# A change to a kernel

A Trainium2 kernel in Tile. Each change is traced through the code before it is run; then its result is given, and at the end why.

## The inputs

From the reference program:

~~~python
D_MODEL = 2048
BATCH = 1
SEQ = 512
DEPTH = 2
EPS = 1e-6
POOL_WINDOWS = (2, 4, 8, 16)
POOL_GROUPS = len(POOL_WINDOWS)
POOL_WIDTH = D_MODEL // 2
POOL_GC = POOL_WIDTH // POOL_GROUPS
DSA_HEADS = 16
DSA_HEAD_DIM = 64
DSA_WIDTH = DSA_HEADS * DSA_HEAD_DIM
IDX_HEADS = 16
IDX_DIM = 64
DSA_MAX_TOPK = 256
Q_BLOCK = 128
SWA_Q_HEADS = 32
SWA_KV_HEADS = 4
SWA_HEAD_DIM = 64
SWA_WIDTH = SWA_Q_HEADS * SWA_HEAD_DIM
WINDOW = 128
NUM_BUCKETS = 32
MAX_DISTANCE = 1024
BIAS_HEADS = 32
EVEN_SPLITS = (POOL_WIDTH, POOL_WIDTH,
               DSA_WIDTH, DSA_HEAD_DIM, DSA_HEAD_DIM,
               DSA_WIDTH,
               IDX_HEADS * IDX_DIM, IDX_DIM, IDX_HEADS)
EVEN_IN = sum(EVEN_SPLITS)
EVEN_OUT_IN = POOL_WIDTH + DSA_WIDTH
ODD_SPLITS = (SWA_WIDTH, SWA_KV_HEADS * SWA_HEAD_DIM, SWA_KV_HEADS * SWA_HEAD_DIM, SWA_WIDTH)
ODD_IN = sum(ODD_SPLITS)
kernel_name = "hybrid_pool_dsa_swa_sink_block"
_drawn_inputs = setup_inputs
def setup_inputs(seed: int = 0) -> dict:
    key = jax.random.key(seed)
    ks = jax.random.split(key, 16)
    n_even = (DEPTH + 1) // 2
    n_odd = DEPTH // 2
    nrm = jax.random.normal
    f32 = jnp.float32
    return {
        "x": nrm(ks[0], (BATCH, SEQ, D_MODEL), f32),
        "rel_bias": 0.5 * nrm(ks[1], (NUM_BUCKETS, BIAS_HEADS), f32),
        "even_norm": 1.0 + 0.02 * nrm(ks[2], (n_even, D_MODEL), f32),
        "even_w_in": nrm(ks[3], (n_even, D_MODEL, EVEN_IN), f32) * D_MODEL ** -0.5,
        "even_pool_w": nrm(ks[4], (n_even, POOL_GROUPS, POOL_GC, POOL_GC), f32) * POOL_GC ** -0.5,
        "even_pool_scale": 1.0 + 0.02 * nrm(ks[5], (n_even, POOL_WIDTH), f32),
        "even_q_gain": 1.0 + 0.02 * nrm(ks[6], (n_even, DSA_HEAD_DIM), f32),
        "even_k_gain": 1.0 + 0.02 * nrm(ks[7], (n_even, DSA_HEAD_DIM), f32),
        "even_w_out": nrm(ks[8], (n_even, EVEN_OUT_IN, D_MODEL), f32) * EVEN_OUT_IN ** -0.5,
        "odd_norm": 1.0 + 0.02 * nrm(ks[9], (n_odd, D_MODEL), f32),
        "odd_w_in": nrm(ks[10], (n_odd, D_MODEL, ODD_IN), f32) * D_MODEL ** -0.5,
        "odd_q_gain": 1.0 + 0.02 * nrm(ks[11], (n_odd, SWA_HEAD_DIM), f32),
        "odd_k_gain": 1.0 + 0.02 * nrm(ks[12], (n_odd, SWA_HEAD_DIM), f32),
        "odd_sinks": nrm(ks[13], (n_odd, SWA_Q_HEADS), f32),
        "odd_w_out": nrm(ks[14], (n_odd, SWA_WIDTH, D_MODEL), f32) * SWA_WIDTH ** -0.5,
    }
def setup_inputs(seed=0):
    import zlib
    import numpy as np
    out = dict(_drawn_inputs(seed))
    spreads = {}
    factors = {'even_norm': 4.275,
     'even_pool_scale': 7.772,
     'even_q_gain': 8.0,
     'even_k_gain': 8.0,
     'odd_norm': 8.0,
     'odd_q_gain': 8.0,
     'odd_k_gain': 8.0,
     'odd_sinks': 43.528}
    for name, (base, spread) in spreads.items():
        noise = np.random.default_rng([zlib.crc32(name.encode()), seed]).standard_normal(out[name].shape)
        drawn = base * np.exp(spread * noise) if base else spread * noise
        out[name] = jnp.asarray(drawn.astype(out[name].dtype))
    for name, factor in factors.items():
        out[name] = (out[name] * factor).astype(out[name].dtype)
    return out
~~~

## The kernel

This version passes the check below.

~~~python
import math
from contextlib import ExitStack
import numpy as np
import concourse.bass as bass
import concourse.tile as tile
from concourse import mybir
from concourse.masks import make_identity
from concourse._compat import with_exitstack
F32 = mybir.dt.float32
F32R = mybir.dt.float32r
BF16 = mybir.dt.bfloat16
AF = mybir.ActivationFunctionType
OP = mybir.AluOpType
AX = mybir.AxisListType
P = 128
T = 512
D = 2048
NK = D // P
NT = T // P
EPS = 1e-6
NEG = -1e30
TAKEN = -3e38
TOPK = 128
POOL_W = (2, 4, 8, 16)
E_IN = 5328
O_IN = 4608
P_IN, P_GATE, DQ, DK, D_GATE, IQ, IK = 0, 1024, 2048, 3072, 3200, 4224, 5248
OQ, OK, OG = 0, 2048, 2560
@with_exitstack
def trunk(ctx, tc, x, rel_bias, even_norm, even_w_in, even_pool_w, even_pool_scale, even_q_gain,
          even_k_gain, even_w_out, odd_norm, odd_w_in, odd_q_gain, odd_k_gain, odd_sinks,
          odd_w_out, onehot0, onehot1, out):
    nc = tc.nc
    V, S, G, PE = nc.vector, nc.scalar, nc.gpsimd, nc.tensor
    cst = ctx.enter_context(tc.tile_pool(name="cst", bufs=1))
    sb = ctx.enter_context(tc.tile_pool(name="sb", bufs=2))
    ps = ctx.enter_context(tc.tile_pool(name="ps", bufs=1, space=bass.MemoryType.PSUM))
    dr = ctx.enter_context(tc.tile_pool(name="dr", bufs=1, space=bass.MemoryType.DRAM))
    ctx.enter_context(tc.manual_schedule())
    def bank(tag):
        return ps.tile([P, 512], F32, tag=tag, name=f"ps_{tag}", bufs=2)
    def s2k():
        return sb.tile([P, 512], F32, tag="s2", name="s2", bufs=4)
    def pt():
        return sb.tile([P, 512], F32R, tag="pt", name="pt", bufs=4)
    def ap(a, off, pat):
        return bass.AP(tensor=a.tensor, offset=a.offset + off, ap=pat)
    def rd(t):
        return t.bitcast(F32)
    x2 = x.rearrange("b t d -> (b t) d")
    o2 = out.rearrange("b t d -> (b t) d")
    w_in0 = even_w_in.rearrange("l k c -> (l k) c")
    w_in1 = odd_w_in.rearrange("l k c -> (l k) c")
    w_out0 = even_w_out.rearrange("l k c -> (l k) c")
    w_out1 = odd_w_out.rearrange("l k c -> (l k) c")
    RAW, HALVES, AHEAD = 3, 6, 4
    loads, raws, parts = [], {}, {}
    done = {"load": 0, "split": 0}
    def plan(views):
        loads.append(views)
        return 2 * len(loads) - 2
    def load_to(n):
        while done["load"] < min(n, len(loads)):
            i = done["load"]
            raw = sb.tile([P, 1024], F32, tag="wr", name="wr", bufs=RAW)
            for view, src in loads[i]:
                if src is None:
                    G.memset(view(raw), 0.0)
                else:
                    nc.sync.dma_start(out=view(raw), in_=src)
            raws[i] = raw
            done["load"] += 1
    def split_to(n):
        while done["split"] < min(n, 2 * len(loads)):
            i = done["split"]
            load_to(i // 2 + 1)
            raw = raws[i // 2][:, i % 2 * 512:i % 2 * 512 + 512]
            hi = sb.tile([P, 512], F32R, tag="wh", name="wh", bufs=HALVES)
            lo = sb.tile([P, 512], F32R, tag="wl", name="wl", bufs=HALVES)
            S.copy(hi, raw)
            later(1, lambda i=i, raw=raw, hi=hi, lo=lo: low_part(i, raw, hi, lo), ("w", i))
            parts[i] = (hi, lo)
            done["split"] += 1
    def low_part(i, raw, hi, lo):
        V.tensor_tensor(out=lo, in0=raw, in1=rd(hi), op=OP.subtract)
        if i % 2:
            load_to(i // 2 + 1 + RAW)
    def plan_cols(w, ncols, c0, k0):
        return plan([(lambda r: r.rearrange("p (k c) -> p k c", k=8),
                      ap(w, k0 * P * ncols + c0, [[ncols, P], [P * ncols, 8], [1, P]]))])
    def plan_rows(w, ncols, c0, k0):
        return plan([(lambda r: r.rearrange("p (k c) -> p k c", k=2),
                      ap(w, k0 * P * ncols + c0, [[ncols, P], [P * ncols, 2], [1, 512]]))])
    def view(n, k):
        split_to(n + 1)
        flush(("w", n))
        return [t.rearrange("p (k c) -> p k c", k=k) for t in parts[n]]
    def mm3(o, wh, wl, xh, xl, start, stop):
        PE.matmul(o, wh, xh, start=start, stop=False)
        PE.matmul(o, wh, xl, start=False, stop=False)
        PE.matmul(o, wl, xh, start=False, stop=stop)
    queue, deferred = [], []
    count = {"queued": 0, "done": 0}
    def col_job(acts, w, ncols, c0, finish, hook=None, t0=0):
        us = [plan_cols(w, ncols, c0, k0) for k0 in (0, 8)]
        def run():
            acc = bank("acc")
            for k in range(NK):
                u = us[k // 8] + k % 8 // 4
                hi, lo = view(u, 4)
                a = acts[k]
                flush(("split", id(a)))
                mm3(acc[:, :T - t0], hi[:, k % 4, :], lo[:, k % 4, :], a[:, 0, t0:], a[:, 1, t0:], k == 0, k == NK - 1)
                if k % 4 == 0:
                    split_to(u + 1 + AHEAD)
                if hook:
                    hook(k)
                if k == NK - 1:
                    finish(acc)
                yield
        queue.append(run())
        count["queued"] += NK
    def row_job(acts, w, ncols, c0, banks, finish, hook=None):
        us = [plan_rows(w, ncols, c0, k0) for k0 in range(0, NK, 2)]
        def run():
            acc = [bank(t) for t in banks]
            for k in range(NK):
                n = us[k // 2] + k % 2
                u = view(n, 1)
                split_to(n + 1 + AHEAD)
                a = acts[k]
                flush(("split", id(a)))
                for i in range(NT):
                    for n, (xx, ww) in enumerate(((0, 0), (1, 0), (0, 1))):
                        PE.matmul(acc[i], a[:, xx, i * P:(i + 1) * P], u[ww][:, 0, :],
                                  start=(k == 0 and n == 0), stop=(k == NK - 1 and n == 2))
                    if hook and i == 0:
                        hook(k)
                    if k == NK - 1:
                        finish(acc, i)
                    yield
        queue.append(run())
        count["queued"] += NT * NK
    def tick():
        for d in deferred:
            d[0] -= 1
        while deferred and deferred[0][0] <= 0:
            deferred.pop(0)[2]()
    def pump(n):
        while n > 0 and queue:
            if next(queue[0], "end") == "end":
                queue.pop(0)
                continue
            n -= 1
            count["done"] += 1
            tick()
    def pump_to(n):
        pump(n - count["done"])
    def later(n, f, tag=None):
        at = next((i for i, d in enumerate(deferred) if d[0] > n), len(deferred))
        deferred.insert(at, [n, tag, f])
    def flush(tag=None):
        while True:
            at = next((i for i, d in enumerate(deferred) if tag is None or d[1] == tag), None)
            if at is None:
                return
            deferred.pop(at)[2]()
    xs = {}
    for c in range(4):
        for i in range(NT):
            xs[i, c] = sb.tile([P, 512], F32, tag="y", name="xs", bufs=16)
    def load_x(c, c0=0, c1=512):
        for i in range(NT):
            nc.sync.dma_start(out=xs[i, c][:, c0:c1], in_=x2[i * P:(i + 1) * P, c * 512 + c0:c * 512 + c1])
    def small_unit(k0, n=4):
        v4 = lambda r: r.rearrange("p (k c) -> p k c", k=4)
        views = [(lambda r: v4(r)[:, :, 208:256], None)]
        for j in range(0, 4, n):
            for a, b, c in ((0, 128, DK), (128, 208, IK)):
                views.append((lambda r, j=j, a=a, b=b: v4(r)[:, j:j + n, a:b],
                              ap(w_in0, (k0 + j) * P * E_IN + c, [[E_IN, P], [P * E_IN, n], [1, b - a]])))
        return plan(views)
    small_us, iq_us = {}, {}
    small_us[0] = small_unit(0, 2)
    iq_us[0, 0] = plan([(lambda r, j=j: r.rearrange("p (k c) -> p k c", k=8)[:, j:j + 4, :],
                         ap(w_in0, j * P * E_IN + IQ, [[E_IN, P], [P * E_IN, 4], [1, P]])) for j in (0, 4)])
    small_us[1] = small_unit(4)
    small_us[2] = small_unit(8)
    iq_us[0, 1] = plan_cols(w_in0, E_IN, IQ, 8)
    small_us[3] = small_unit(12)
    x_first = {}
    def load_first(k, queue):
        x_first[k] = s2k()
        queue.dma_start(out=x_first[k].rearrange("p (i c) -> p i c", i=NT),
                          in_=ap(x2, k * P, [[D, P], [P * D, NT], [1, P]]))
    vrow = sb.tile([P, 512], F32, tag="gt", name="vrow", bufs=2)[0:40, 0:P]
    nc.scalar.dma_start(out=vrow[0:NK], in_=ap(even_norm, 0, [[P, NK], [1, P]]))
    load_first(0, nc.sync)
    load_first(1, nc.scalar)
    load_to(2)
    load_x(0, 256, 512)
    load_to(3)
    load_x(0, 0, 256)
    load_x(1)
    ident = cst.tile([P, P], F32, name="ident")
    make_identity(nc, ident)
    flip = cst.tile([P, P], F32, name="flip")
    G.memset(flip, 0.0)
    G.affine_select(out=flip, in_=flip, compare_op=OP.not_equal, fill=1.0, base=1 - P, pattern=[[1, P]],
                    channel_multiplier=1)
    vecs = cst.tile([P, 40], F32, name="vecs")
    gain0, gain1, pscale = vecs[:, 0:16], vecs[:, 16:32], vecs[:, 32:40]
    qg0 = cst.tile([P, 1], F32, name="qg0")
    qg1 = cst.tile([P, 1], F32, name="qg1")
    kg0 = cst.tile([P, 64], F32, name="kg0")
    kg1 = cst.tile([P, 64], F32, name="kg1")
    sinks = cst.tile([P, 32], F32, name="sinks")
    relb = cst.tile([33, 32], F32, name="relb")
    for r0, n, src in ((16, NK, odd_norm), (32, 8, even_pool_scale)):
        nc.scalar.dma_start(out=vrow[r0:r0 + n], in_=ap(src, 0, [[P, n], [1, P]]))
    warm = cst.tile([P, 1], F32, name="warm")
    G.memset(warm, 0.0)
    S.activation(warm, warm, AF.Tanh)
    def load_constants():
        for h in range(2):
            nc.sync.dma_start(out=qg0[h * 64:(h + 1) * 64], in_=ap(even_q_gain, 0, [[1, 64], [1, 1]]))
            nc.sync.dma_start(out=qg1[h * 64:(h + 1) * 64], in_=ap(odd_q_gain, 0, [[1, 64], [1, 1]]))
        nc.sync.dma_start(out=kg0, in_=ap(even_k_gain, 0, [[0, P], [1, 64]]))
        nc.sync.dma_start(out=kg1, in_=ap(odd_k_gain, 0, [[0, P], [1, 64]]))
        nc.sync.dma_start(out=sinks, in_=ap(odd_sinks, 0, [[0, P], [1, 32]]))
        nc.sync.dma_start(out=relb[0:32, :], in_=rel_bias)
    mhalf = cst.tile([P, 32], F32, name="mhalf")
    G.memset(mhalf, -0.5)
    halves = cst.tile([P, 2], BF16, name="halves")
    G.memset(halves, 0.0)
    G.memset(halves[0:64, 0:1], 1.0)
    G.memset(halves[64:128, 1:2], 1.0)
    G.memset(relb, 1.0)
    cinv = cst.tile([P, 4, 16], F32, name="cinv")
    cnt = cst.tile([P, 16], F32, name="cnt")
    G.iota(cnt, pattern=[[1, 16]], base=1, channel_multiplier=0, allow_small_or_imprecise_dtypes=True)
    for g, w in enumerate(POOL_W):
        V.tensor_scalar(out=cinv[:, g, :], in0=cnt, scalar1=float(w), scalar2=None, op0=OP.min)
    V.reciprocal(out=cinv, in_=cinv)
    def rsqrt(v, n, name):
        r = cst.tile([P, n], F32, name=name + "r", tag="rs_r", bufs=2)
        u = cst.tile([P, n], F32, name=name + "u", tag="rs_u", bufs=2)
        G.tensor_tensor(out=r, in0=v, in1=mhalf[:, :n], op=OP.pow)
        G.tensor_tensor(out=u, in0=r, in1=v, op=OP.mult)
        G.tensor_tensor(out=u, in0=u, in1=r, op=OP.mult)
        G.tensor_scalar(out=u, in0=u, scalar1=-0.5, scalar2=1.5, op0=OP.mult, op1=OP.add)
        o = cst.tile([P, n], F32, name=name, tag="rs_o", bufs=4)
        G.tensor_tensor(out=o, in0=r, in1=u, op=OP.mult)
        return o
    def head_scale(ss, rstd, rstd2, shape, extra, name):
        n = shape[0] * shape[1]
        v = cst.tile([P, n], F32, name=name + "v", tag="rs_v", bufs=2)
        v3 = v.rearrange("p (a b) -> p a b", a=shape[0])
        V.tensor_tensor(out=v3, in0=ss, in1=rstd2[:, :, None].to_broadcast([P, shape[0], shape[1]]),
                        op=OP.mult)
        G.tensor_scalar(out=v, in0=v, scalar1=1.0 / 64, scalar2=EPS, op0=OP.mult, op1=OP.add)
        r = rsqrt(v, n, name)
        o = cst.tile([P, n], F32, name=name + "o", tag="hs_o", bufs=4)
        o3 = o.rearrange("p (a b) -> p a b", a=shape[0])
        G.tensor_tensor(out=o3, in0=r.rearrange("p (a b) -> p a b", a=shape[0]),
                        in1=rstd[:, :, None].to_broadcast([P, shape[0], shape[1]]), op=OP.mult)
        if extra != 1.0:
            G.tensor_scalar(out=o, in0=o, scalar1=extra, scalar2=None, op0=OP.mult)
        return o3
    def token_scales(ssq, name):
        v = cst.tile([P, NT], F32, name=name + "v")
        V.tensor_scalar(out=v, in0=ssq, scalar1=1.0 / D, scalar2=EPS, op0=OP.mult, op1=OP.add)
        r = rsqrt(v, NT, name)
        rstd = cst.tile([P, NT], F32, name=name + "rstd")
        rstd2 = cst.tile([P, NT], F32, name=name + "rstd2")
        rh = cst.tile([P, NT], F32, name=name + "rh")
        G.tensor_copy(out=rstd, in_=r)
        G.tensor_tensor(out=rstd2, in0=rstd, in1=rstd, op=OP.mult)
        G.tensor_scalar(out=rh, in0=rstd, scalar1=0.5, scalar2=None, op0=OP.mult)
        R = cst.tile([P, 512], F32, tag="R", name=name + "R", bufs=1)
        back = [cst.tile([P, NT], F32, name=name + n) for n in ("back", "back2")]
        def spread(tag):
            b = bank(tag)
            for i in range(NT):
                PE.matmul(b[:, i * P:(i + 1) * P], rh[:, i:i + 1].to_broadcast([P, P]), ident,
                          start=True, stop=True)
            S.copy(R, b)
            b = bank(tag)
            PE.matmul(b[:, 0:NT], flip, rstd, start=True, stop=True)
            V.tensor_copy(out=back[0], in_=b[:, 0:NT])
            V.tensor_tensor(out=back[1], in0=back[0], in1=back[0], op=OP.mult)
        return rstd, rstd2, R, spread, back
    def rev(v):
        return v.rearrange("p (b q) -> p b q", q=P)[:, :, ::-1]
    def fwd(v):
        return v.rearrange("p (b q) -> p b q", q=P)
    def stack(src, t0, n, scale=None, then=None):
        q = sb.tile([P, 2, 512], F32R, tag="qS", name="qS", bufs=3)
        half = [(slice(h * 64, h * 64 + 64), slice(64 - h * 64, 128 - h * 64)) for h in range(2)]
        for h, (a, o) in enumerate(half):
            if scale is None:
                S.copy(rev(q[a, h, :n]), fwd(src[a, t0:t0 + n]))
            else:
                S.activation(rev(q[a, h, :n]), fwd(src[a, t0:t0 + n]), AF.Copy, scale=scale[a, 0:1])
        def low():
            for h, (a, o) in enumerate(half):
                if scale is None:
                    V.tensor_tensor(out=rev(q[o, h, :n]), in0=fwd(src[a, t0:t0 + n]),
                                    in1=rev(rd(q[a, h, :n])), op=OP.subtract)
                else:
                    V.scalar_tensor_tensor(out=rev(q[o, h, :n]), in0=fwd(src[a, t0:t0 + n]),
                                           scalar=scale[a, 0:1], in1=rev(rd(q[a, h, :n])),
                                           op0=OP.mult, op1=OP.subtract)
            if then:
                then(q)
        later(2, low)
        return q
    def silu(src, R, then):
        u = s2k()
        t = sb.tile([P, 512], F32, tag="gt", name="gt", bufs=2)
        V.tensor_tensor(out=u, in0=src, in1=R, op=OP.mult)
        later(2, lambda: S.activation(t, u, AF.Tanh))
        def last():
            V.scalar_tensor_tensor(out=t, in0=t, scalar=1.0, in1=u, op0=OP.add, op1=OP.mult)
            then(t)
        later(4, last)
    y = {}
    def y_tile(k):
        y[k] = sb.tile([P, 512], F32, tag="y", name="y", bufs=16)
        return y[k]
    def split_tile(src, name):
        a = sb.tile([P, 2, 512], F32R, tag="h", name=name, bufs=16)
        S.copy(a[:, 0, :], src)
        later(2, lambda: V.tensor_tensor(out=a[:, 1, :], in0=src, in1=rd(a[:, 0, :]), op=OP.subtract),
              ("split", id(a)))
        return a
    D_EXP, D_SUM, D_NORM = (4, 5), 8, 11
    W_LG, W_V0, W_V1 = 0.67, 0.1, 0.8
    class Pair:
        def __init__(self, pool, nb, off, units, width, fill, products, vals, sink=None, yk=0):
            self.pool, self.off, self.units, self.width = pool, off, units, width
            self.fill, self.products, self.vals, self.sink, self.yk = fill, products, vals, sink, yk
            self.L, self.ob = [], {}
        def start(self):
            for h in range(2):
                l = self.pool.tile([P, self.off[-1]], F32, tag="L", name="L", bufs=4)
                self.L.append(l)
            self.fill(self.L)
        def logits(self, h, q, rq, grow):
            l = self.L[h]
            nmx = cst.tile([P, NT], F32, tag="nmx", name="nmx", bufs=4)
            ss = cst.tile([P, NT], F32, tag="ss", name="ss", bufs=4)
            rs = cst.tile([P, NT], F32, tag="rs", name="rs", bufs=4)
            es = cst.tile([P, NT], F32, tag="es", name="es", bufs=4)
            def total():
                if self.sink is not None:
                    V.tensor_tensor(out=ss, in0=ss, in1=es, op=OP.add)
                V.reciprocal(out=rs, in_=ss)
            def norm():
                for b in range(NT):
                    lb = l[:, self.off[b]:self.off[b + 1]]
                    S.activation(lb, lb, AF.Copy, scale=rs[:, b:b + 1])
            for step in self.products:
                s = bank("S")
                for b, dst, n, k0, kn, kt in step:
                    for part in range(2):
                        PE.matmul(s[:, dst:dst + kn], q[:, h, b * P:(b + 1) * P], kt()[:, part, k0:k0 + kn],
                                  start=part == 0, stop=part == 1)
                for b, dst, n, k0, kn, kt in step:
                    lb = l[:, self.off[b]:self.off[b + 1]]
                    V.scalar_tensor_tensor(out=lb, in0=s[:, dst:dst + n], scalar=rq[:, b, h:h + 1],
                                           in1=grow(h, b, lb), op0=OP.mult, op1=OP.add)
                b0, b1 = step[0][0], step[-1][0] + 1
                m = nmx[:, b0:b1]
                if b1 - b0 == 1:
                    V.reduce_max(out=m, in_=l[:, self.off[b0]:self.off[b1]], axis=AX.X, negate=self.sink is None)
                else:
                    V.reduce_max(out=m, in_=l[:, self.off[b0]:self.off[b1]].rearrange("p (b n) -> p b n", b=b1 - b0),
                                 axis=AX.X, negate=self.sink is None)
                if self.sink is not None:
                    V.tensor_scalar(out=m, in0=m, scalar1=self.sink(h), scalar2=-1.0, op0=OP.max, op1=OP.mult)
                def exps(b0=b0, b1=b1, last=step is self.products[-1]):
                    for b in range(b0, b1):
                        lb = l[:, self.off[b]:self.off[b + 1]]
                        S.activation(lb, lb, AF.Exp, bias=nmx[:, b:b + 1], scale=1.0, accum_out=ss[:, b:b + 1])
                    if last and self.sink is not None:
                        S.activation(es, nmx, AF.Exp, bias=self.sink(h), scale=1.0)
                later(D_EXP[self.sink is not None], exps, self)
                if step is self.products[-1]:
                    later(D_SUM, total, self)
                    later(D_NORM, norm, self)
                yield
        def values(self):
            flush(self)
            self.yt = y_tile(self.yk)
            us = self.units
            waiting = []
            for n0 in range(0, len(us), 2):
                grp = us[n0:n0 + 2]
                tb = bank("T")
                for n, u in enumerate(grp):
                    for h in range(2):
                        PE.transpose(tb[:, (2 * n + h) * P:(2 * n + h + 1) * P], self.L[h][:, u[1]:u[1] + P], ident)
                w = 256 * len(grp)
                hi, lo = pt(), pt()
                def parted(w=w, hi=hi, lo=lo, tb=tb):
                    S.copy(hi[:, :w], tb[:, :w])
                    V.tensor_tensor(out=lo[:, :w], in0=tb[:, :w], in1=rd(hi[:, :w]), op=OP.subtract)
                later(1, parted, (self, n0))
                waiting.append((n0, grp, hi, lo))
                yield
                if len(waiting) == 2:
                    self.products_of(*waiting.pop(0))
                    yield
            while waiting:
                self.products_of(*waiting.pop(0))
                yield
        def products_of(self, n0, grp, hi, lo):
            flush((self, n0))
            for n, u in enumerate(grp):
                half = u[0] // 2
                if half not in self.ob:
                    self.ob[half] = bank("O")
                o = self.ob[half][:, u[0] % 2 * 256:u[0] % 2 * 256 + 256]
                for part in range(2):
                    PE.matmul(o, self.vals(u[2]), (hi, lo)[part][:, n * 256:(n + 1) * 256],
                              start=u[3] and part == 0, stop=u[4] and part == 1)
                if u[4] and u[0] % 2 == 1:
                    self.combine(half)
        def combine(self, half):
            o4 = self.ob[half].rearrange("p (b h q) -> p b h q", b=2, h=2)
            t = sb.tile([P, 2, P], F32, tag="ot", name="ot", bufs=2)
            yv = rev(self.yt[:, half * 256:(half + 1) * 256])
            def copies():
                S.copy(t[0:64], o4[64:128, :, 0, :])
                S.copy(t[64:128], o4[0:64, :, 1, :])
            def adds():
                V.tensor_tensor(out=yv[0:64], in0=o4[0:64, :, 0, :], in1=t[0:64], op=OP.add)
                V.tensor_tensor(out=yv[64:128], in0=o4[64:128, :, 1, :], in1=t[64:128], op=OP.add)
            later(1, copies, (self, "y"))
            later(2, adds, (self, "y"))
    def q_job(acts, w, ncols, c0, gain, qs, j, scales):
        def finish(acc):
            q = stack(acc, 0, 512, gain)
            sq = s2k()
            S.activation(rev(sq), fwd(acc), AF.Square)
            two, one = s2k().bitcast(BF16), s2k().bitcast(BF16)
            s3 = (two[:, 0:512], two[:, 512:1024], one[:, 0:512])
            S.copy(s3[0], sq)
            def rest():
                G.tensor_tensor(out=sq, in0=sq, in1=s3[0], op=OP.subtract)
                G.tensor_copy(out=s3[1], in_=sq)
                G.tensor_tensor(out=s3[2], in0=sq, in1=s3[1], op=OP.subtract)
            later(1, rest)
            def stats():
                b = bank("T")
                for i in range(NT):
                    for n in range(3):
                        PE.matmul(b[:, 2 * i:2 * i + 2], s3[n][:, i * P:(i + 1) * P], halves,
                                  start=n == 0, stop=n == 2)
                def scale():
                    rstd, rstd2 = scales()
                    qs[j] = (q, head_scale(b[:, 0:8].rearrange("p (i h) -> p i h", i=NT), rstd, rstd2,
                                           (NT, 2), 0.125, f"rq{j}"))
                later(1, scale)
            later(16, stats)
        col_job(acts, w, ncols, c0, finish)
    def attend(pairs, qs, grow, pumps, before, after, mid=None):
        n = len(pairs)
        for j in range(n + 1):
            before(j)
            lg = vl = iter(())
            if j < n:
                q, rq = qs[j]
                def two(j=j, q=q, rq=rq):
                    for h in range(2):
                        yield from pairs[j].logits(h, q, rq, grow)
                lg = two()
            if j:
                vl = pairs[j - 1].values()
            total = max(0, pumps(j) - count["done"])
            nl, nv = 2 * len(pairs[0].products), 2 * -(-len(pairs[0].units) // 2)
            steps = [(W_LG * i / nl, lg) for i in range(nl)] + [(W_V0 + W_V1 * i / nv, vl) for i in range(nv)]
            flush("after")
            spent = 0
            for at, g in sorted(steps, key=lambda t: t[0]):
                pump(int(at * total) - spent)
                spent = max(spent, int(at * total))
                next(g, None)
                if mid and g is lg and at == steps[nl - 1][0]:
                    later(2, lambda j=j: mid(j))
            for g in (lg, vl):
                for _ in g:
                    pass
            later(3, lambda j=j: after(j), "after")
            if j + 1 < n:
                pairs[j + 1].start()
            pump(total - spent)
    lay0 = tc.tile_pool(name="lay0", bufs=1)
    l0 = lay0.__enter__()
    kT = l0.tile([P, 2, 512], F32R, name="kT")
    vv = l0.tile([P, NT, P], F32R, name="vv")
    MO = (0, 128, 384, 768, 1280)
    mask = l0.tile([P, 1280], BF16, name="mask")
    G.memset(mask[:, 0:128], 0.0)
    G.affine_select(out=mask[:, 0:128], in_=mask[:, 0:128], compare_op=OP.is_ge, fill=NEG, base=P - 1,
                    pattern=[[-1, P]], channel_multiplier=-1)
    mix_scope = tc.tile_pool(name="mix", bufs=1)
    mx = mix_scope.__enter__()
    ikT = mx.tile([P, 2, 512], F32R, name="ikT")
    SO = {1: 0, 2: 256, 3: 640}
    score = mx.tile([P, 1152], F32, name="score")
    G.memset(score, 0.0)
    for b in (1, 2, 3):
        d = score[:, SO[b] + b * P:SO[b] + (b + 1) * P]
        G.affine_select(out=d, in_=d, compare_op=OP.is_ge, fill=NEG, base=P - 1, pattern=[[-1, P]],
                        channel_multiplier=-1)
    x1 = dr.tile([T, D], F32, name="x1")
    acts = {}
    def x_tile(k):
        b = bank("O")
        for i in range(NT):
            src = x_first[k][:, i * P:(i + 1) * P] if k in x_first else xs[i, k // 4][:, k % 4 * P:(k % 4 + 1) * P]
            PE.transpose(b[:, i * P:(i + 1) * P], src, ident)
        a = sb.tile([P, 2, 512], F32R, tag="h", name="h", bufs=16)
        S.activation(a[:, 0, :], b, AF.Copy, scale=gain0[:, k:k + 1])
        V.scalar_tensor_tensor(out=a[:, 1, :], in0=b, scalar=gain0[:, k:k + 1], in1=rd(a[:, 0, :]),
                               op0=OP.mult, op1=OP.subtract)
        acts[k] = a
    rv0 = dr.tile([16, 640], F32, name="rv0")
    rv1 = dr.tile([32, 512], F32, name="rv1")
    def bias_rows(oh, n0, n1, heads, dst):
        n = n1 - n0
        t = sb.tile([P, 512], F32, tag="gt", name="oh", bufs=2)
        nc.sync.dma_start(out=t[0:33, :n], in_=oh[:, n0:n1])
        def product():
            b = bank("O")
            PE.matmul(b[0:heads, :n], relb[:, 0:heads], t[0:33, :n], start=True, stop=True)
            later(1, lambda: keep(b))
        def keep(b):
            S.copy(t[0:heads, :n], b[0:heads, :n])
            nc.sync.dma_start(out=dst[:, n0:n1], in_=t[0:heads, :n])
        later(3, product)
    def bias_tile(pool, rv, ncols, h, n):
        g = pool.tile([P, n], F32, tag="G", name="G", bufs=2)
        nc.sync.dma_start(out=g, in_=ap(rv, h * ncols, [[1, P], [1, n]]))
        return g
    small_ps = [bank("S"), bank("S"), bank("T"), bank("T")]
    iq_ps = [bank("acc")]
    ssq_p = cst.tile([P, NT, 4], F32, name="ssq_p")
    s_half = [small_us[k // 4] + k % 4 // 2 for k in range(NK)]
    q_half = [iq_us[0, k // 8] + k % 8 // 4 for k in range(NK)]
    iq_st = []
    for j in range(1, 8):
        col_job(acts, w_in0, E_IN, IQ + j * P, lambda acc: stack(acc, 0, 384, then=iq_st.append),
                t0=P)
    split_to(1)
    def vectors(r0, r1):
        vb = bank("O")
        PE.transpose(vb[:, 0:r1], vrow[0:r1], ident[0:r1, 0:r1])
        V.tensor_copy(out=vecs[:, r0:r1], in_=vb[:, r0:r1])
    vectors(0, NK)
    x_tile(0)
    flush()
    split_to(max(s_half[0], q_half[0]) + 1)
    flush()
    x_tile(1)
    for k in range(NK):
        sh, sl = view(s_half[k], 2)
        ih, il = view(q_half[k], 4)
        a = acts[k]
        mm3(iq_ps[0][:, :384], ih[:, k % 4, :], il[:, k % 4, :], a[:, 0, P:], a[:, 1, P:], k == 0, k == NK - 1)
        if k + 2 < NK:
            x_tile(k + 2)
        n = min(k + 3, NK - 1)
        split_to(max(s_half[n], q_half[n]) + 1 + k + 3 - n)
        for i in range(NT):
            for n, (xx, ww) in enumerate(((0, sh), (1, sh), (0, sl))):
                PE.matmul(small_ps[i][:, 0:256], a[:, xx, i * P:(i + 1) * P], ww[:, k % 2, :],
                          start=(k == 0 and n == 0), stop=(k == NK - 1 and n == 2))
        tick()
        if k == 1:
            load_x(2)
            vectors(NK, 40)
            V.tensor_scalar(out=pscale, in0=pscale, scalar1=2.0, scalar2=None, op0=OP.mult)
        if k == 3:
            load_x(3)
        if k == 6:
            load_constants()
        if k in (7, 8, 13):
            bias_rows(*{7: (onehot0, 0, 512, 16, rv0), 8: (onehot0, 512, 640, 16, rv0),
                        13: (onehot1, 0, 512, 32, rv1)}[k])
        if 3 <= k < 11:
            for m in (2 * (k - 3), 2 * (k - 3) + 1):
                sq = rd(pt())
                S.activation(sq, xs[m % 4, m // 4], AF.Square, accum_out=ssq_p[:, m % 4, m // 4:m // 4 + 1])
        if k == 11:
            ssq = cst.tile([P, NT], F32, name="ssq")
            V.reduce_sum(out=ssq, in_=ssq_p, axis=AX.X)
            rstd, rstd2, R, spread, back0 = token_scales(ssq, "n0")
    qs0 = {}
    pw = even_pool_w.rearrange("l g c d -> (l g c) d")
    pooled, pws = {}, {}
    def pool_in(g, half):
        def finish(acc):
            a = mx.tile([P, 528], F32, tag="pa", name="pa", bufs=1)
            G.memset(a[:, 0:16], 0.0)
            V.tensor_tensor(out=a[:, 16:528], in0=acc, in1=R, op=OP.mult)
            prev, w = a, 1
            for n in range(g + 1):
                t = mx.tile([P, 528], F32, tag="pss", name="pss", bufs=2)
                lo = 2 * w - 1
                G.tensor_tensor(out=t[:, lo:528], in0=prev[:, lo:528], in1=prev[:, lo - w:528 - w], op=OP.add)
                prev, w = t, 2 * w
            hi, lo = pt(), pt()
            d = s2k()
            def differ():
                G.tensor_tensor(out=d[:, 0:16], in0=prev[:, 16:32], in1=cinv[:, g, :], op=OP.mult)
                G.tensor_tensor(out=d[:, 0:16], in0=d[:, 0:16], in1=a[:, 16:32], op=OP.subtract)
                V.scalar_tensor_tensor(out=d[:, 16:512], in0=prev[:, 32:528], scalar=1.0 / w, in1=a[:, 32:528],
                                       op0=OP.mult, op1=OP.subtract)
            later(2 * g + 4, differ)
            def parted():
                S.copy(hi, d)
                V.tensor_tensor(out=lo, in0=d, in1=rd(hi), op=OP.subtract)
            later(2 * g + 6, parted)
            pooled[g, half] = (hi, lo)
            if half == 0:
                raw = s2k()
                nc.sync.dma_start(out=raw.rearrange("p (k d) -> p k d", k=2),
                                  in_=ap(pw, g * 256 * 256, [[256, P], [P * 256, 2], [1, 256]]))
                ph = mx.tile([P, 512], F32R, tag="ph", name="ph", bufs=1)
                pl = mx.tile([P, 512], F32R, tag="pl", name="pl", bufs=1)
                def weights():
                    S.copy(ph, raw)
                    V.tensor_tensor(out=pl, in0=raw, in1=rd(ph), op=OP.subtract)
                later(12, weights)
                pws[g] = [t.rearrange("p (k d) -> p k d", k=2) for t in (ph, pl)]
        col_job(acts, w_in0, E_IN, P_IN + (2 * g + half) * P, finish)
    def pool_gate(g, m):
        def finish(acc):
            def mix(gt):
                ph, pl = pws[g]
                b = bank("O")
                for k in range(2):
                    mm3(b, ph[:, k, m * P:(m + 1) * P], pl[:, k, m * P:(m + 1) * P], *pooled[g, k],
                        k == 0, k == 1)
                V.scalar_tensor_tensor(out=y_tile(2 * g + m), in0=b, scalar=pscale[:, 2 * g + m:2 * g + m + 1],
                                       in1=gt, op0=OP.mult, op1=OP.mult)
            silu(acc, R, mix)
        col_job(acts, w_in0, E_IN, P_GATE + (2 * g + m) * P, finish)
    scales = lambda: back0
    for g in range(4):
        pool_in(g, 0)
        pool_in(g, 1)
        if g > 1:
            q_job(acts, w_in0, E_IN, DQ + (g - 2) * P, qg0, qs0, g - 2, scales)
        pool_gate(g, 0)
        pool_gate(g, 1)
    gates, ready = {}, set()
    def gated(j, k, last):
        if j in gates and j in ready:
            ready.discard(j)
            G.tensor_tensor(out=y[k], in0=y[k], in1=gates.pop(j), op=OP.mult)
            if k >= last:
                give(k)
    def gate_job(acts, w, ncols, c0, j, R, hook=None):
        def finish(acc):
            silu(acc, R, lambda t: (gates.__setitem__(j, t), gated(j, 8 + j, 14)))
        col_job(acts, w, ncols, c0, finish, hook)
    ya = {}
    def give(k):
        ya[k] = split_tile(y[k], "yh")
    base0 = count["queued"]
    q_job(acts, w_in0, E_IN, DQ + 2 * P, qg0, qs0, 2, scales)
    for j in range(8):
        if 0 < j < 6:
            q_job(acts, w_in0, E_IN, DQ + (j + 2) * P, qg0, qs0, j + 2, scales)
        gate_job(acts, w_in0, E_IN, D_GATE + j * P, j, R, (lambda k: 11 < k and give(k - 12)) if j == 7 else None)
    x1n = {}
    acts1 = {}
    res = {}
    ssq1_p = cst.tile([P, NT, 4], F32, name="ssq1_p")
    def x1_tile(k):
        b = bank("acc")
        for i in range(NT):
            PE.transpose(b[:, i * P:(i + 1) * P], x1n[i, k // 4][:, k % 4 * P:(k % 4 + 1) * P], ident)
        a = sb.tile([P, 2, 512], F32R, tag="h", name="h1", bufs=16)
        acts1[k] = a
        def parted():
            S.activation(a[:, 0, :], b, AF.Copy, scale=gain1[:, k:k + 1])
            V.scalar_tensor_tensor(out=a[:, 1, :], in0=b, scalar=gain1[:, k:k + 1], in1=rd(a[:, 0, :]),
                                   op0=OP.mult, op1=OP.subtract)
        later(1, parted, ("split", id(a)))
    def out0_job(s, banks):
        def finish(acc, i):
            t = sb.tile([P, 512], F32, tag="y", name="x1n", bufs=16)
            x1n[i, s] = t
            V.tensor_tensor(out=t, in0=acc[i], in1=res[i], op=OP.add)
            nc.sync.dma_start(out=x1[i * P:(i + 1) * P, s * 512:(s + 1) * 512], in_=t)
            later(2, lambda: S.activation(rd(pt()), t, AF.Square, accum_out=ssq1_p[:, i, s:s + 1]))
        def hook(k):
            if s == 0 and k + 4 < 14:
                give(k + 4)
            if s == 3 and 0 < k < 13:
                x1_tile(k - 1)
            if k in (8, 9, 10, 11):
                i = k - 8
                res[i] = s2k()
                nc.sync.dma_start(out=res[i], in_=x2[i * P:(i + 1) * P, s * 512:(s + 1) * 512])
        row_job(ya, w_out0, D, s * 512, banks, finish, hook)
    for s in range(4):
        out0_job(s, ("T", "T", "O", "O") if s % 2 else ("acc", "S", "S", "acc"))
    kv0 = count["queued"]
    row_job(acts1, w_in1, O_IN, OK, ("S", "S", "T", "T"), lambda kv, i: i == NT - 1 and kv_done(kv),
            lambda k: k in (1, 2, 3, 4) and x1_tile(k + 11))
    qs1 = {}
    sc1 = {}
    scales1 = lambda: sc1["back"]
    split_to(done["split"] + 4)
    stack(iq_ps[0], 0, 384, then=iq_st.append)
    ssk = cst.tile([P, NT], F32, name="ssk")
    iwf = mx.tile([P, NT, 16], F32, name="iwf")
    iw = mx.tile([P, NT, 16], F32, name="iw")
    rw = cst.tile([P, NT], F32, name="rw")
    kdt = sb.tile([P, NT, 256], F32, tag="qS", name="kdt", bufs=3)
    kds = [kdt[:, i, :] for i in range(NT)]
    kd3 = [kd.rearrange("p (a r d) -> p a r d", a=2, r=2) for kd in kds]
    kst = {}
    sqk = s2k()
    G.tensor_scalar(out=rw, in0=rstd, scalar1=1.0 / 32, scalar2=None, op0=OP.mult)
    for i in range(NT):
        S.activation(sqk[:, i * 64:(i + 1) * 64], small_ps[i][:, 0:64], AF.Square, accum_out=ssk[:, i:i + 1])
    for i in range(NT):
        S.activation(vv[:, i, 0:64], small_ps[i][:, 64:128], AF.Copy, scale=rstd[:, i:i + 1])
    def small_a():
        kst["rk"] = head_scale(ssk[:, :, None], rstd, rstd2, (NT, 1), 1.0, "rk0")
        for i in range(NT):
            p = small_ps[i]
            V.tensor_scalar(out=kd3[i][:, 0, :, :], in0=p[:, None, 128:192].to_broadcast([P, 2, 64]),
                            scalar1=rstd[:, i:i + 1], scalar2=None, op0=OP.mult)
            V.tensor_scalar(out=iwf[:, i, :], in0=p[:, 192:208], scalar1=rstd[:, i:i + 1],
                            scalar2=rw[:, i:i + 1], op0=OP.mult, op1=OP.mult)
    def small_b():
        for i in range(NT):
            p = small_ps[i]
            V.scalar_tensor_tensor(out=vv[:, i, 64:128], in0=p[:, 64:128], scalar=rstd[:, i:i + 1],
                                   in1=rd(vv[:, i, 0:64]), op0=OP.mult, op1=OP.subtract)
    def small_c():
        for i in range(NT):
            for r in range(2):
                V.scalar_tensor_tensor(out=kd3[i][:, 1, r, :], in0=small_ps[i][:, 0:64],
                                       scalar=kst["rk"][:, i, 0:1], in1=kg0, op0=OP.mult, op1=OP.mult)
    later(2, small_a)
    later(4, small_b)
    later(10, small_c)
    def key_pair():
        for n, t in ((0, ikT), (1, kT)):
            b = bank("O")
            for i in range(NT):
                PE.transpose(b[:, i * P:(i + 1) * P], kds[i][:, n * P:(n + 1) * P], ident)
            def parted(b=b, t=t):
                S.copy(t[:, 0, :], b)
                V.tensor_tensor(out=t[:, 1, :], in0=b, in1=rd(t[:, 0, :]), op=OP.subtract)
            later(1, parted)
    def flip_weights():
        b = bank("O")
        PE.matmul(b[:, 0:64], flip, iwf.rearrange("p i h -> p (i h)"), start=True, stop=True)
        later(1, lambda: V.tensor_copy(out=iw.rearrange("p i h -> p (i h)"), in_=b[:, 0:64]))
    pump(6)
    spread("O")
    pump(8)
    key_pair()
    pump(2)
    flip_weights()
    def index_scores(j):
        q = iq_st[j]
        for h in range(2):
            for b in (1, 2, 3):
                n = (b + 1) * P
                s = bank("S")
                for part in range(2):
                    PE.matmul(s[:, :n], q[:, h, (b - 1) * P:b * P], ikT[:, part, :n],
                              start=part == 0, stop=part == 1)
                r = s2k()
                def relu(r=r, s=s, n=n):
                    S.activation(r[:, :n], s[:, :n], AF.Relu)
                def add(r=r, n=n, b=b, h=h):
                    c = score[:, SO[b]:SO[b] + n]
                    V.scalar_tensor_tensor(out=c, in0=r[:, :n], scalar=iw[:, b, 2 * j + h:2 * j + h + 1],
                                           in1=c, op0=OP.mult, op1=OP.add)
                later(1, relu)
                later(3, add)
                yield
    pump(4)
    for j in range(8):
        while len(iq_st) <= j:
            pump(1)
        pump(2)
        for _ in index_scores(j):
            pump(2)
    flush()
    for b in (1, 2, 3):
        c = score[:, SO[b]:SO[b] + (b + 1) * P]
        for _ in range(TOPK // 8):
            m8 = cst.tile([P, 8], F32, tag="m8", name="m8", bufs=2)
            V.max(out=m8, in_=c)
            V.match_replace(out=c, in_to_replace=m8, in_values=c, imm_value=TAKEN)
            pump(3)
        V.tensor_scalar(out=mask[:, MO[b]:MO[b + 1]], in0=c, scalar1=-2e38, scalar2=NEG,
                        op0=OP.is_gt, op1=OP.mult)
    while len(y) < 7 or 0 not in qs0:
        pump(1)
    while len(y) < 8:
        pump(1)
    flush()
    mix_scope.__exit__(None, None, None)
    att_scope = tc.tile_pool(name="att0", bufs=1)
    at = att_scope.__enter__()
    G0 = {}
    def fill0(j):
        def fill(L):
            for h in range(2):
                g = G0.pop((j, h))
                for b in range(NT):
                    n = (b + 1) * P
                    G.tensor_tensor(out=L[h][:, MO[b]:MO[b + 1]], in0=g[:, 512 - n:512],
                                    in1=mask[:, MO[b]:MO[b + 1]], op=OP.add)
        return fill
    def load_bias0(j):
        for h in range(2):
            G0[j, h] = bias_tile(at, rv0, 640, 2 * j + h, 512)
    units0 = [(b, MO[b] + c * P, c, c == 0, c == b) for b in range(NT) for c in range(b + 1)]
    prod0 = [[(b, 0, (b + 1) * P, 0, max((b + 1) * P, 256), lambda: kT)] for b in range(NT)]
    pairs = [Pair(at, NT, MO, units0, 0, fill0(j), prod0, lambda c: vv[:, c, :], yk=8 + j) for j in range(8)]
    load_bias0(0)
    pairs[0].start()
    pump(6)
    def before0(j):
        if j + 1 < 8:
            load_bias0(j + 1)
    def after0(j):
        if j:
            ready.add(j - 1)
            gated(j - 1, 7 + j, 14)
    attend(pairs, qs0, lambda h, b, lb: lb,
           lambda j: base0 + (28 * (j + 1) if j < 8 else 224 + 14 * NT), before0, after0)
    flush()
    att_scope.__exit__(None, None, None)
    lay0.__exit__(None, None, None)
    lay1 = tc.tile_pool(name="lay1", bufs=1)
    l1 = lay1.__enter__()
    kn = l1.tile([P, NT, 4, 64], F32, name="kn")
    vv1 = l1.tile([P, NT, 4, P], F32R, name="vv1")
    kts = {}
    def kv_done(kv):
        rstd, rstd2 = sc1["rstd"], sc1["rstd2"]
        ssk1 = cst.tile([P, NT, 4], F32, name="ssk1")
        for i in range(NT):
            sq = s2k()
            S.activation(sq[:, 0:256], kv[i][:, 0:256], AF.Square)
            V.reduce_sum(out=ssk1[:, i, :], in_=sq[:, 0:256].rearrange("p (g d) -> p g d", g=4), axis=AX.X)
        rk = head_scale(ssk1, rstd, rstd2, (NT, 4), 1.0, "rk1")
        for i in range(NT):
            src = kv[i][:, 256:512].rearrange("p (g d) -> p g d", g=4)
            S.activation(vv1[:, i, :, 0:64], src, AF.Copy, scale=rstd[:, i:i + 1])
            V.scalar_tensor_tensor(out=vv1[:, i, :, 64:128], in0=src, scalar=rstd[:, i:i + 1],
                                   in1=rd(vv1[:, i, :, 0:64]), op0=OP.mult, op1=OP.subtract)
        for g in range(4):
            for i in range(NT):
                V.scalar_tensor_tensor(out=kn[:, i, g, :], in0=kv[i][:, g * 64:(g + 1) * 64],
                                       scalar=rk[:, i, g:g + 1], in1=kg1, op0=OP.mult, op1=OP.mult)
    def key_tile(g, tag):
        b = bank(tag)
        for i in range(NT):
            PE.transpose(b[0:64, i * P:(i + 1) * P], kn[:, i, g, :], ident)
        t = l1.tile([P, 2, 512], F32R, tag="kT", name="kT1", bufs=1)
        for h in range(2):
            o = slice(h * 64, h * 64 + 64)
            S.copy(t[o, 0, :], b[0:64])
            V.tensor_tensor(out=t[o, 1, :], in0=b[0:64], in1=rd(t[0:64, 0, :]), op=OP.subtract)
        kts[g] = t
    def gate1_job(j, hook=None):
        def finish(acc):
            silu(acc, sc1["R"], lambda t: (gates.__setitem__(j, t), gated(j, j, 14)))
        col_job(acts1, w_in1, O_IN, OG + j * P, finish, hook)
    q_job(acts1, w_in1, O_IN, OQ, qg1, qs1, 0, scales1)
    q_job(acts1, w_in1, O_IN, OQ + P, qg1, qs1, 1, scales1)
    base1 = count["queued"]
    q_job(acts1, w_in1, O_IN, OQ + 2 * P, qg1, qs1, 2, scales1)
    for j in range(16):
        if 0 < j < 14:
            q_job(acts1, w_in1, O_IN, OQ + (j + 2) * P, qg1, qs1, j + 2, scales1)
        gate1_job(j, (lambda k: 11 < k and give(k - 12)) if j == 15 else None)
    pump_to(kv0 + 3 * NT)
    ssq1 = cst.tile([P, NT], F32, name="ssq1")
    V.reduce_sum(out=ssq1, in_=ssq1_p, axis=AX.X)
    sc1["rstd"], sc1["rstd2"], sc1["R"], spread, sc1["back"] = token_scales(ssq1, "n1")
    pump(12)
    spread("O")
    pump_to(kv0 + NT * NK + 14)
    key_tile(0, "O")
    G1 = {}
    def load_bias1(j):
        for h in range(2):
            G1[j, h] = bias_tile(l1, rv1, 512, 2 * j + h, 384)
    units1 = [(b, b * 256 + c * P, max(b - 1, 0) + c if b else 0, c == 0, c == 1 or b == 0)
              for b in range(NT) for c in range(1 if b == 0 else 2)]
    def prods1(g):
        return [[(b, b % 2 * 256, 256, max(b - 1, 0) * P, 256, lambda: kts[g]) for b in (b0, b0 + 1)]
                for b0 in (0, 2)]
    cur = {}
    pairs = []
    for j in range(16):
        pairs.append(Pair(l1, NT, (0, 256, 512, 768, 1024), units1, 0, lambda L: None, prods1(j // 4),
                          lambda c, j=j: vv1[:, c, j // 4, :],
                          sink=lambda h, j=j: sinks[:, 2 * j + h:2 * j + h + 1], yk=j))
    load_bias1(0)
    pairs[0].start()
    def before1(j):
        cur["j"] = j
    def after1(j):
        if j + 1 < 16:
            load_bias1(j + 1)
        if j:
            ready.add(j - 1)
            gated(j - 1, j - 1, 14)
    def mid1(j):
        if j % 4 == 3 and j < 15:
            key_tile(j // 4 + 1, "S")
    def grow1(h, b, lb):
        g = G1[cur["j"], h]
        return g[:, 128:384] if b == 0 else g[:, 0:256]
    while 0 not in qs1 or 0 not in kts:
        pump(1)
    def out_job(s, banks):
        def finish(acc, i):
            r = res[i]
            V.tensor_tensor(out=r, in0=acc[i], in1=r, op=OP.add)
            nc.sync.dma_start(out=o2[i * P:(i + 1) * P, s * 512:(s + 1) * 512], in_=r)
        def hook(k):
            if s == 0 and k + 4 < 14:
                give(k + 4)
            if k in (8, 9, 10, 11):
                i = k - 8
                res[i] = s2k()
                nc.sync.dma_start(out=res[i], in_=x1[i * P:(i + 1) * P, s * 512:(s + 1) * 512])
        row_job(ya, w_out1, D, s * 512, banks, finish, hook)
    out_job(0, ("acc", "S", "S", "acc"))
    attend(pairs, qs1, grow1,
           lambda j: base1 + (30 * (j + 1) if j < 16 else 480 + 14 * NT), before1, after1, mid1)
    for s in range(1, 4):
        out_job(s, ("T", "T", "O", "O") if s % 2 else ("acc", "S", "S", "acc"))
    pump_to(count["queued"])
    flush()
    lay1.__exit__(None, None, None)
_INS = ["x", "rel_bias", "even_norm", "even_w_in", "even_pool_w", "even_pool_scale", "even_q_gain",
        "even_k_gain", "even_w_out", "odd_norm", "odd_w_in", "odd_q_gain", "odd_k_gain", "odd_sinks",
        "odd_w_out"]
def _onehots():
    starts = list(range(16)) + [16, 21, 27, 35, 46, 59, 77, 99, 128, 166, 216, 280, 363, 470]
    bucket = lambda n: max(i for i, s in enumerate(starts) if s <= n)
    a = np.zeros((33, 640), np.float32)
    for c in range(640):
        a[bucket(max(511 - c, 0)), c] = 1.0
    b = np.zeros((33, 512), np.float32)
    for c in range(512):
        d = 255 - c
        if 0 <= d < 128:
            b[bucket(d), c] = 1.0
        else:
            b[32, c] = NEG
    return a, b
def kernel(**inputs):
    import concourse.bacc as bacc
    from concourse.bass_utils import run_bass_kernel_spmd
    nc = bacc.Bacc("TRN2", target_bir_lowering=False, num_devices=1)
    arrays, args = {}, []
    a, b = _onehots()
    given = [(n, np.ascontiguousarray(inputs[n])) for n in _INS] + [("onehot0", a), ("onehot1", b)]
    for name, v in given:
        arrays[f"in_{name}"] = v
        args.append(nc.dram_tensor(f"in_{name}", v.shape, mybir.dt.from_np(v.dtype), kind="ExternalInput").ap())
    args.append(nc.dram_tensor("out_0", (1, T, D), F32, kind="ExternalOutput").ap())
    with tile.TileContext(nc) as tc:
        trunk(tc, *args)
    r = run_bass_kernel_spmd(nc, [arrays], core_ids=[0])
    return r.results[0]["out_0"]
~~~

## The check

Each version is built for the chip and then run in the instruction-level simulator with its race detector on. The run must end, and the outputs must be finite and agree with the reference within bounds. A version can fail by a data race, a semaphore race, a deadlock, NaN or inf, wrong values, a read of memory that it has not written, or a refusal by the build. The simulator fills memory that was never written with NaN and refuses most reads of bytes that still belong to an earlier tile. Tile gives a tile its slot at its first write; tiles of one tag take their slots in the order in which the code first writes them, while other ready work may be reordered; a deadlock over slots is found when the kernel is built. The race detector takes semaphore waits and drains, with what follows from them, as order. Queue order serves between TensorE's matmuls and transposes, except in the row-tile case below; on another engine it does not order a compute instruction's write after an earlier compute instruction's read, whatever the distance. It also counts as data races, when nothing orders them, two engines on one PSUM bank and 32-partition quadrant, reads included; two matmuls from different row tiles of one tiling mode into one bank and quadrant; and two Pool instructions in which different Q7 cores both read or both write the same 16 partitions, the cores being counted from each operand's start partition. A wait on an engine's compute instruction covers its earlier compute instructions. Most reads of SBUF or PSUM bytes last written under another tensor's name are refused, padding included.

## Change 1, to the kernel above

~~~diff
--- before.py
+++ after.py
@@ -222,13 +222,13 @@
     G.memset(warm, 0.0)
     S.activation(warm, warm, AF.Tanh)
     def load_constants():
+        nc.sync.dma_start(out=relb[0:32, :], in_=rel_bias)
         for h in range(2):
             nc.sync.dma_start(out=qg0[h * 64:(h + 1) * 64], in_=ap(even_q_gain, 0, [[1, 64], [1, 1]]))
             nc.sync.dma_start(out=qg1[h * 64:(h + 1) * 64], in_=ap(odd_q_gain, 0, [[1, 64], [1, 1]]))
         nc.sync.dma_start(out=kg0, in_=ap(even_k_gain, 0, [[0, P], [1, 64]]))
         nc.sync.dma_start(out=kg1, in_=ap(odd_k_gain, 0, [[0, P], [1, 64]]))
         nc.sync.dma_start(out=sinks, in_=ap(odd_sinks, 0, [[0, P], [1, 32]]))
-        nc.sync.dma_start(out=relb[0:32, :], in_=rel_bias)
     mhalf = cst.tile([P, 32], F32, name="mhalf")
     G.memset(mhalf, -0.5)
     halves = cst.tile([P, 2], BF16, name="halves")
@@ -562,22 +562,25 @@
     vectors(0, NK)
     x_tile(0)
     flush()
-    split_to(max(s_half[0], q_half[0]) + 1)
+    x_tile(1)
+    split_to(q_half[0] + 1)
     flush()
-    x_tile(1)
-    for k in range(NK):
-        sh, sl = view(s_half[k], 2)
-        ih, il = view(q_half[k], 4)
-        a = acts[k]
-        mm3(iq_ps[0][:, :384], ih[:, k % 4, :], il[:, k % 4, :], a[:, 0, P:], a[:, 1, P:], k == 0, k == NK - 1)
+    for k in range(NK + 1):
+        if k < NK:
+            sh, sl = view(s_half[k], 2)
+            a = acts[k]
+            for n, (xx, ww) in enumerate(((0, sh), (1, sh), (0, sl))):
+                for i in range(NT):
+                    PE.matmul(small_ps[i][:, 0:256], a[:, xx, i * P:(i + 1) * P], ww[:, k % 2, :],
+                              start=(k == 0 and n == 0), stop=(k == NK - 1 and n == 2))
+        if k:
+            ih, il = view(q_half[k - 1], 4)
+            mm3(iq_ps[0][:, :384], ih[:, (k - 1) % 4, :], il[:, (k - 1) % 4, :], acts[k - 1][:, 0, P:],
+                acts[k - 1][:, 1, P:], k == 1, k == NK)
         if k + 2 < NK:
             x_tile(k + 2)
         n = min(k + 3, NK - 1)
         split_to(max(s_half[n], q_half[n]) + 1 + k + 3 - n)
-        for i in range(NT):
-            for n, (xx, ww) in enumerate(((0, sh), (1, sh), (0, sl))):
-                PE.matmul(small_ps[i][:, 0:256], a[:, xx, i * P:(i + 1) * P], ww[:, k % 2, :],
-                          start=(k == 0 and n == 0), stop=(k == NK - 1 and n == 2))
         tick()
         if k == 1:
             load_x(2)
~~~

### Trace

1. Hunks in order.
 - `load_constants`: the `relb[0:32, :]` DMA moves from last to first on the same queue.
 - Prologue: `x_tile(1)` now precedes the split. The split goes to `q_half[0] + 1`.
 - Loop: it becomes `range(NK + 1)`. The small-projection matmuls (banks S, S, T, T) move to the top of the trip, with the part loop outside the token loop. The index matmul (`iq_ps[0]`, tag acc) lags one trip. `split_to` (tags wr, wh, wl) and `tick()` run a 17th time.

2. relb. `G.memset(relb, 1.0)` is in code before the call at `k == 6`, and the first `product` reading `relb` comes from `bias_rows` at k=7 with `later(3, ...)`. The bytes have the same writer and reader order, which Tile tracks. Closed.

3. Prologue. `x_first[0]` and `x_first[1]` are both loaded earlier, and `gain0` is written by `vectors(0, NK)`. `x_tile(0)` and `x_tile(1)` fit in the two O slots as vector and tile readers release them. `split_to(3)` equals the old `max(0, 2) + 1`. Closed.

4. Accumulation flags. For each `i`, the first matmul is at k=0, n=0 and the last at k=15, n=2. Each `small_ps[i]` is its own bank, so interleaving i inside n opens one group per bank. The index group starts at `k == 1` and stops at `k == NK`, in its own bank. `start` clears a whole 2 KiB bank in the quadrants written (the Trainium skill, PSUM page), and no other group lives there. Values are unchanged.

5. Half numbers. `plan` returns 2*len-2, so small0 is 0-1, iq0 2-3, small1 4-5, small2 6-7, iq1 8-9, small3 10-11, and the first queued `col_job` (j=1) owns 12-15.
 - `s_half`: 0,0,1,1,4,4,5,5,6,6,7,7,10,10,11,11.
 - `q_half`: 2 four times, then 3, 8, 9.

6. Does the lagged index read collide with reuse of six slots? Half n waits until one of the six slots is free.
 - Trip 0 splits to 3, trip 1 to 5, trip 3 to 6.
 - Trip 5: `split_to(9)` needs halves 0-2. Half 2 is last read by index step 3, issued in trip 4.
 - Trip 9: `split_to(11)` needs two slots, and halves 4 and 5 were last read in trips 5 and 7. Half 3 is last read by index step 7 in trip 8.
 - Trip 15: `split_to(15)`: half 14 needs 8, last read in trip 12.
 - Trip 16: n=15, so 11+1+16+3-15 = 16. Half 15 needs one slot, and half 10 was last read in trip 13.
 So the loop itself closes.

7. After the loop stands `split_to(done["split"] + 4)`. Before the change `done` was 15, giving halves 15-18. Now it is 16, giving halves 16-19. Half 18 takes the slot of 12 and half 19 that of 13. Neither 12 nor 13 has been read yet: their readers are in the queued `col_job`, where `u = us[k // 8] + k % 8 // 4` gives half 12 for k=0..3 and half 13 for k=4..7.

8. Is a write ahead of those readers already fatal? In the earlier version `S.copy(hi, raw)` for half 18 waits on ScalarE until the tensor queue has run k=0..3. Those come in `pump(6)`, which issues k=0..5. They need the second acc slot, `acts`, and halves 12 and 13, whose low parts were run by the loop's ticks. None of that is behind the blocked copy, so that version proceeds. Step 7 is therefore harmless for half 18 but open for half 19.

9. Half 19 needs k=6 and k=7. `pump(6)` stops after k=5. Next in code is `spread("O")`, and only then `pump(8)`, which issues k=6 and 7. So does anything in `spread` on the tensor queue need ScalarE work placed after the copy of half 19?

10. O banks (2 slots). `x_tile(15)` comes at trip 13. `bias_rows` at k=13 does `later(3, product)`, and ticks 14, 15 and the new 16 run it, so `product` takes its O bank inside the loop. `keep` goes to `later(1, ...)` and runs at the first pump tick; its `S.copy(t[0:heads, :n], b[0:heads, :n])` is thus after the half 19 copy on ScalarE. `spread` takes an O bank for the `rh` matmuls (the slot left by `x_tile(15)`), then `S.copy(R, b)`, then a second `b = bank(tag)` for `PE.matmul(b[:, 0:NT], flip, rstd, ...)`. That second bank needs either the `product` bank, freed by `keep`, or the first `spread` bank, freed by `S.copy(R, b)`. Both copies sit behind the half 19 copy.

11. The cycle:
 - ScalarE's `S.copy(hi, raw)` for half 19 waits for tensor steps k=6 and 7.
 - Those stand behind the `flip` matmul in the tensor stream.
 - The `flip` matmul waits for an O slot, which only a later ScalarE copy frees.
 ScalarE is strict FIFO and matmuls start in program order (the Trainium skill, TensorE page), so issued in code order neither queue can step around. VectorE is caught as well: `low_part` for half 19 wants the wl slot of half 13.

12. Could scheduling dissolve it? `tc.manual_schedule()` wraps the whole body, and its rules are not among the printed lines. The hand-placed `later`, `flush` and `pump` calls fit a schedule that keeps code order on each engine. If ready copies could pass the blocked one, `keep` and `S.copy(R, b)` would free the O slots and the cycle would open. This is the main uncertainty.

13. Raw slots: load 9 reuses the slot of load 6. Its halves 12 and 13 were split in trips 13 and 14, with low parts run by those trips' ticks, so that does not add to the cycle. No new cross-engine bank sharing, unwritten read or illegal operand was found.

14. Weighing: values and dependencies of the moved matmuls hold. The extra trip raises `done["split"]` to 16, which pushes the fixed look-ahead one half too far, past the point where `spread` needs ScalarE. With per-engine code order this is a slot deadlock on every run, found at build. The forecast is a deadlock; a pass remains possible only if other ready work is allowed past the blocked copy.

Verdict before the run: it deadlocks (chance of passing: 24 in 100).

### Result

The version deadlocked.

~~~text
DeadlockException: Deadlock detected!
Tile wh_740 (needed by I-742, InstTensorCopy from kernel.py::80) is waiting for a slot of tag 'wh' (without tag= or offset=, a tile's tag is its name) of pool 'sb' (bufs=6); all of that tag's slots are held by wh_694, wh_715, wh_722, wh_731, wh_734, wh_737.
Tile ps_O_823 (needed by I-824, InstMatmult from kernel.py::289) is waiting for a slot of tag 'O' of pool 'ps' (bufs=2); all of that tag's slots are held by ps_O_725, ps_O_817.
If the tiles on a line above must be live at the same time, raise bufs= for their tag or give some of them another tag.
  line 988, in kernel: with tile.TileContext(nc) as tc:
~~~

## Trying a fix

Step 11 found it. `wh_740` is half 19, whose slot `wh_694`, half 13, still holds; `ps_O_823` is the second bank in `spread`, behind `ps_O_725` (`product`) and `ps_O_817` (first `spread` bank). The look-ahead must end at half 18: 16 + 3 = 19 halves.

~~~diff
--- before.py
+++ after.py
@@ -721,5 +721,5 @@
     sc1 = {}
     scales1 = lambda: sc1["back"]
-    split_to(done["split"] + 4)
+    split_to(done["split"] + 3)
     stack(iq_ps[0], 0, 384, then=iq_st.append)
     ssk = cst.tile([P, NT], F32, name="ssk")
~~~

The last copy before `pump(6)` is again that of half 18, which needs only steps k=0 to 3, all inside that pump. `keep` and `S.copy(R, b)` can then free the O banks. Half 19 comes at k=12, after half 13's last read at k=7. `product` still runs one tick earlier than in the kernel above, but its bank is free by then. A race or another slot fault hidden by the failed build is the remaining, small risk. Chance of passing: 92 in 100.

The patched version passed the check.

The patched version passed: the build found no slot cycle and the check no race or wrong value; it was not run on a chip. The patch cures the fault and adds no order. It gives up the split of half 19 before `pump(6)`, which the kernel above did not have either. The loop's `split_to` still grows with k, so the literal 3 depends on the trip count. The message gives no indices. That `ps_O_725` is the `product` bank follows from the order in which the code takes the O banks. That `wh_740` is half 19 follows from the count of halves, and the patched version, which moves only the split of that half, bears it out. "The last copy before `pump(6)`" is the last `wh` copy only; `stack` puts more ScalarE copies after it.

## Why change 1 failed

The rule is that a fixed look-ahead may go only as far as the half whose slot is freed before the next matmul that needs a later ScalarE copy. It comes from `HALVES` = 6 together with code order on ScalarE and TensorE.

Before the change the loop ended at k=15, where 11+1+15+3-15 = 15. The later split of four therefore stopped at half 18, whose slot is freed by the step k=3, inside `pump(6)`.

On a chip. The build stops while the instructions are being ordered, so no program exists and nothing reaches a chip.

The trace in hindsight. The forecast was right. Steps 7 and 9 to 11 decided it, and they hold.

Step 5 is loosely put in "2 four times, then 3, 8, 9": `q_half` holds each of 2, 3, 8 and 9 four times, and step 6 uses it so.

Step 12 left open whether ready copies could pass the blocked one, since the rules of `tc.manual_schedule()` are not printed. The result settles that nothing passed it in a way that opened the cycle.

The patched version bears out the count: with the extra trip kept and one half fewer split after the loop, the build goes through.

To carry over. When a loop gains a drain trip, recompute every look-ahead that uses its index, and follow the extra split into later fixed look-aheads, to see whether the slot's last reader is issued before the next matmul that needs a ScalarE copy behind it.
